# Bias strip refresh moved ahead within the vector engine's loop, with the PSUM bias table shifted by three columns

A Trainium2 kernel in Tile, reviewed for correctness before it was run.

## The reference

~~~python
import numpy as np
def setup_inputs():
    B, H, S = (2, 8, 2112)
    max_rel = 16
    return {'logits': np.random.randn(B, H, S, S).astype(np.float32), 'rel_bias': np.random.randn(H, 2 * max_rel + 1).astype(np.float32)}
def reference(logits, rel_bias):
    B, H, S, _ = logits.shape
    max_rel = 16
    pos = np.arange(S)
    rel = pos[:, None] - pos[None, :]
    rel_clipped = np.clip(rel, -max_rel, max_rel) + max_rel
    bias = rel_bias[:, rel_clipped].copy()
    logits = logits + bias[None, :, :, :]
    logits = logits - logits.max(axis=-1, keepdims=True)
    exp = np.exp(logits)
    return (exp / exp.sum(axis=-1, keepdims=True)).astype(np.float32)
import numpy as _np_drawn
_drawn = setup_inputs
def setup_inputs():
    _np_drawn.random.seed(92544728)
    return _drawn()
~~~

## The kernel before

This version passed the check below.

~~~python
from contextlib import ExitStack
import concourse.bass as bass
import concourse.tile as tile
from concourse import bass_utils, mybir
from concourse._compat import with_exitstack
FP32 = mybir.dt.float32
I32 = mybir.dt.int32
EXP = mybir.ActivationFunctionType.Exp
ALU = mybir.AluOpType
ENG = mybir.EngineType
@with_exitstack
def kernel_body(
    ctx: ExitStack,
    tc: tile.TileContext,
    logits: bass.AP,
    rel_bias: bass.AP,
    out: bass.AP,
):
    nc = tc.nc
    P = 128
    B, H, S, S2 = logits.shape
    assert S == S2
    MR = 16
    W = 2 * MR + 1
    ROWS = B * H * S // P
    PB = S // ROWS
    assert ROWS * P == B * H * S and PB * ROWS == S and PB == H == 8
    R = 6
    NBUF = 4
    STEP = R * NBUF
    HALF = R // 2
    N = (ROWS - 2 * HALF) // R + 2
    LOOP = (N - 2) // NBUF * STEP
    assert ROWS == (N - 2) * R + 2 * HALF and N % NBUF == 1
    MW = S + ROWS - 1
    FW = S + STEP - 1
    BIG = 3.0e38
    LOW, PAD = 32, 2560
    io = ctx.enter_context(tc.tile_pool(name="io", bufs=1))
    X = [io.tile([P, R * S], FP32, tag=f"X{b}", name=f"X{b}") for b in range(NBUF)]
    F = io.tile([P, FW], FP32, tag="F", name="F")
    rbS = io.tile([P, W], FP32, tag="rbS", name="rbS")
    nmax = io.tile([P, STEP], FP32, tag="nmax", name="nmax")
    tot = io.tile([P, STEP], FP32, tag="tot", name="tot")
    rec = io.tile([P, STEP], FP32, tag="rec", name="rec")
    ip = io.tile([P, 3, PB], I32, tag="ip", name="ip")
    ps = ctx.enter_context(tc.tile_pool(name="ps", bufs=1, space=bass.MemoryType.PSUM))
    M = ps.tile([P, 4096], FP32, tag="M", name="M")
    def view(t, offset, dims):
        return bass.AP(tensor=t.tensor, offset=t.offset + offset, ap=[[list(t.ap[0])[0], P]] + dims)
    def rows(t, j, n):
        return bass.AP(tensor=t.tensor, offset=t.offset + j * S, ap=[[ROWS * S, P], [1, n * S]])
    with tc.tile_critical(no_gpsimd_drain=True):
        ld = [nc.alloc_semaphore(f"ld{b}") for b in range(NBUF)]
        st = [nc.alloc_semaphore(f"st{b}") for b in range(NBUF)]
        added = nc.alloc_semaphore("added")
        expd = nc.alloc_semaphore("expd")
        scaled = nc.alloc_semaphore("scaled")
        inv = nc.alloc_semaphore("inv")
        rb = nc.alloc_semaphore("rb")
        idx = nc.alloc_semaphore("idx")
        dve = nc.alloc_semaphore("dve")
        even = nc.alloc_semaphore("even")
        landed = tc.alloc_semaphore("landed")
        def take(eng, sem, n):
            eng.wait_ge(sem, n).then_inc(sem, -n)
        def load(j, b, n=R):
            nc.sync.dma_start(out=X[b][:, 0 : n * S], in_=rows(logits, j, n)).then_inc(ld[b], 16)
        def store(j, b, n=R, sem=None):
            take(nc.scalar, scaled, n)
            nc.scalar.dma_start(out=rows(out, j, n), in_=X[b][:, 0 : n * S]).then_inc(sem or st[b], 16)
        v = nc.vector
        done = [0]
        def then(ins):
            done[0] += 1
            ins.then_inc(dve, 1)
        def settle():
            v.wait_ge(dve, done[0])
        then(v.memset(F[:, 0 : H * W], 0.0))
        nc.scalar.wait_ge(dve, 1)
        nc.scalar.dma_start(
            out=bass.AP(tensor=F.tensor, offset=F.offset, ap=[[PB * list(F.ap[0])[0], P // PB], [1, H * W]]),
            in_=bass.AP(
                tensor=rel_bias.tensor, offset=rel_bias.offset, ap=[[0, P // PB], [1, H * W]]
            ),
        ).then_inc(rb, 16)
        load(0, 0, HALF)
        pad = X[NBUF - 1]
        nc.sync.dma_start(
            out=bass.AP(tensor=pad.tensor, offset=pad.offset + LOW * list(pad.ap[0])[0],
                        ap=[[4 * list(pad.ap[0])[0], 15], [1, PAD]]),
            in_=bass.AP(tensor=logits.tensor, offset=logits.offset + (LOW * ROWS + HALF + (NBUF - 2) * R) * S,
                        ap=[[4 * ROWS * S, 15], [1, PAD]]),
        ).then_inc(even, 16)
        for n in range(1, NBUF - 1):
            load(HALF + (n - 1) * R, n)
        take(nc.sync, even, 16)
        load(HALF + (NBUF - 2) * R, NBUF - 1)
        nc.gpsimd.iota(ip[:, 0], pattern=[[0, PB]], base=0, channel_multiplier=1).then_inc(idx, 1)
        nc.gpsimd.iota(ip[:, 2], pattern=[[1, PB]], base=0, channel_multiplier=0).then_inc(idx, 1)
        SC = H * W
        mask = [F[:, SC + i * PB : SC + (i + 1) * PB] for i in range(9)]
        dp, dh, eq, hm, gt, le, lt, ra, rz = mask
        Q = 32
        RB, RT, RC, RW = [SC + 9 * PB + 2 * Q * i for i in range(4)]
        then(v.memset(F[:, RB : RB + 2 * Q], 0.0))
        v.wait_ge(idx, 2)
        then(v.tensor_scalar(out=ip[:, 1], in0=ip[:, 0], scalar1=3, scalar2=7,
                             op0=ALU.logical_shift_right, op1=ALU.bitwise_and))
        settle()
        then(v.tensor_tensor(out=dh, in0=ip[:, 1], in1=ip[:, 2], op=ALU.subtract))
        then(v.tensor_scalar(out=ip[:, 0], in0=ip[:, 0], scalar1=7, scalar2=None, op0=ALU.bitwise_and))
        settle()
        then(v.tensor_tensor(out=dp, in0=ip[:, 0], in1=ip[:, 2], op=ALU.subtract))
        then(v.tensor_scalar(out=hm, in0=dh, scalar1=0.0, scalar2=None, op0=ALU.is_equal))
        settle()
        for m, op in ((eq, ALU.is_equal), (gt, ALU.is_gt), (le, ALU.is_le), (lt, ALU.is_lt)):
            then(v.tensor_scalar(out=m, in0=dp, scalar1=0.0, scalar2=None, op0=op))
        v.wait_ge(rb, 16)
        settle()
        then(v.tensor_tensor(
            out=view(F, 0, [[W, H], [1, W]]), in0=view(F, 0, [[W, H], [1, W]]),
            in1=view(F, SC + 3 * PB, [[1, H], [0, W]]), op=ALU.mult))
        settle()
        then(v.tensor_reduce(out=F[:, RB : RB + W], in_=view(F, 0, [[1, W], [W, H]]),
                             axis=mybir.AxisListType.X, op=ALU.add))
        settle()
        then(v.transpose(out=F[:, RT : RT + 2 * Q], in_=F[:, RB : RB + 2 * Q]))
        settle()
        then(v.tensor_copy(out=view(F, RC, [[Q, 2], [PB, Q // PB], [1, PB]]),
                           in_=view(F, RT, [[Q, 2], [PB, Q // PB], [0, PB]])))
        settle()
        then(v.transpose(out=F[:, RW : RW + 2 * Q], in_=F[:, RC : RC + 2 * Q]))
        settle()
        then(v.tensor_copy(out=rbS[:, :], in_=F[:, RW : RW + W]))
        settle()
        low, high = rbS[:, W - 1 : W], rbS[:, 0:1]
        then(v.tensor_scalar(out=ra, in0=gt, scalar1=low, scalar2=None, op0=ALU.mult))
        then(v.tensor_scalar(out=rz, in0=gt, scalar1=low, scalar2=None, op0=ALU.mult))
        then(v.tensor_tensor(
            out=view(F, 0, [[W, PB], [1, W]]), in0=view(F, SC + 2 * PB, [[1, PB], [0, W]]),
            in1=view(rbS, W - 1, [[0, PB], [-1, W]]), op=ALU.mult))
        settle()
        then(v.scalar_tensor_tensor(out=ra, in0=le, scalar=high, in1=ra, op0=ALU.mult, op1=ALU.add))
        then(v.scalar_tensor_tensor(out=rz, in0=lt, scalar=high, in1=rz, op0=ALU.mult, op1=ALU.add))
        settle()
        U = ROWS - 1 - MR
        then(v.tensor_tensor(
            out=view(M, U, [[ROWS, PB], [1, W]]), in0=view(F, 0, [[W, PB], [1, W]]),
            in1=view(F, SC + 8 * PB, [[1, PB], [0, W]]), op=ALU.add))
        then(v.tensor_copy(out=view(M, U + W, [[ROWS, PB], [1, ROWS - W]]),
                           in_=view(F, SC + 7 * PB, [[1, PB], [0, ROWS - W]])))
        then(v.tensor_copy(out=M[:, 0:U], in_=low.to_broadcast([P, U])))
        then(v.tensor_copy(out=M[:, U + PB * ROWS : MW], in_=high.to_broadcast([P, MW - U - PB * ROWS])))
        settle()
        def strip(j):
            v.tensor_copy(out=F[:, :], in_=M[:, bass.ds(ROWS - STEP - j, FW)]).then_inc(dve, 1)
        def add(b, bias, n=R):
            take(v, ld[b], 16)
            for r in range(n):
                x = X[b][:, r * S : (r + 1) * S]
                v.tensor_tensor_reduce(
                    out=x, in0=x, in1=bias(r), scale=-1.0, scalar=BIG,
                    op0=ALU.add, op1=ALU.min, accum_out=nmax[:, b * R + r : b * R + r + 1],
                ).then_inc(added, 1)
        def part(r0):
            return lambda r: F[:, STEP - 1 - r0 - r : STEP - 1 - r0 - r + S]
        def exps(b, n=R):
            for r in range(n):
                x = X[b][:, r * S : (r + 1) * S]
                take(nc.scalar, added, 1)
                nc.scalar.activation(
                    out=x, in_=x, func=EXP, scale=-1.0, bias=nmax[:, b * R + r : b * R + r + 1],
                    accum_out=tot[:, b * R + r : b * R + r + 1],
                ).then_inc(expd, 1)
        def scale(b, n=R):
            for r0 in range(0, n, HALF):
                c = b * R + r0
                take(v, expd, HALF)
                v.reciprocal(out=rec[:, c : c + HALF], in_=tot[:, c : c + HALF]).then_inc(inv, 1)
                take(v, inv, 1)
                for r in range(r0, r0 + HALF):
                    x = X[b][:, r * S : (r + 1) * S]
                    v.tensor_scalar_mul(out=x, in0=x, scalar1=rec[:, b * R + r : b * R + r + 1]).then_inc(scaled, 1)
        v.sem_inc(dve, -done[0])
        add(0, lambda r: M[:, ROWS - 1 - r : ROWS - 1 - r + S], HALF)
        scale(0, HALF)
        with nc.Fori(HALF, HALF + LOOP - STEP + 1, STEP, engines=[ENG.DVE]) as j:
            strip(j)
            take(v, dve, 1)
            for i in range(NBUF):
                add((i + 1) % NBUF, part(i * R))
                scale((i + 1) % NBUF)
        strip(ROWS - STEP)
        take(v, dve, 1)
        for i in range(NBUF):
            n = R if i < NBUF - 1 else HALF
            add((i + 1) % NBUF, part(HALF + i * R), n)
            scale((i + 1) % NBUF, n)
        exps(0, HALF)
        store(0, 0, HALF)
        with nc.Fori(HALF, HALF + LOOP - STEP + 1, STEP, engines=[ENG.Activation]) as j:
            for i in range(NBUF):
                exps((i + 1) % NBUF)
                store(j + i * R, (i + 1) % NBUF)
        for i in range(NBUF):
            n = R if i < NBUF - 1 else HALF
            exps((i + 1) % NBUF, n)
            store(HALF + LOOP + i * R, (i + 1) % NBUF, n, None if i < NBUF - 1 else landed)
        first = HALF + (NBUF - 1) * R
        with nc.Fori(first, first + LOOP - STEP + 1, STEP, engines=[ENG.SP]) as j:
            for b in range(NBUF):
                take(nc.sync, st[b], 16)
                load(j + b * R, b)
        take(nc.sync, st[0], 16)
        load(ROWS - HALF, 0, HALF)
        for b in range(1, NBUF):
            take(nc.sync, st[b], 16)
    nc.sync.wait_ge(landed, nc.sync.to_reg(16), synchronizes=[nc.sync.lower_ap(out)])
_INS = ['logits', 'rel_bias']
_OUTS = [((2, 8, 2112, 2112), 'float32')]
def kernel(**inputs):
    import numpy as _np
    import concourse.bacc as _bacc
    import concourse.tile as _tile
    from concourse import mybir as _mybir
    from concourse.bass_utils import run_bass_kernel_spmd as _run
    nc = _bacc.Bacc("TRN2", target_bir_lowering=False, num_devices=1)
    arrays, args = {}, []
    for name in _INS:
        a = _np.ascontiguousarray(inputs[name])
        if a.dtype.kind in "iu":
            a = a.astype(_np.int64)
        arrays[f"in_{name}_dram"] = a
        args.append(nc.dram_tensor(f"in_{name}_dram", a.shape, _mybir.dt.from_np(a.dtype), kind="ExternalInput").ap())
    for i, (shape, dtype) in enumerate(_OUTS):
        dt = _mybir.dt.from_np(_np.dtype(dtype))
        args.append(nc.dram_tensor(f"out_{i}_dram", shape, dt, kind="ExternalOutput").ap())
    with _tile.TileContext(nc) as tc:
        kernel_body(tc, *args)
    r = _run(nc, [arrays], core_ids=[0])
    got = tuple(r.results[0][f"out_{i}_dram"] for i in range(len(_OUTS)))
    return got[0]
~~~

## The change

The vector engine copies a 24-row window of the Toeplitz bias table from PSUM into the SBUF strip `F` once per loop trip. This version makes that copy one trip early, right after the last adds that use the old strip and before the scaling that waits for the exponentials, so the copy fills time in which the vector engine would wait. The table in `M` moves up by `HALF` columns with extra low-side padding, so the last prefetched window starts at column 0 and the tail can use the same `part(i * R)` indexing as the loop.

~~~diff
--- before.py
+++ after.py
@@ -143,19 +143,19 @@
         settle()
         then(v.scalar_tensor_tensor(out=ra, in0=le, scalar=high, in1=ra, op0=ALU.mult, op1=ALU.add))
         then(v.scalar_tensor_tensor(out=rz, in0=lt, scalar=high, in1=rz, op0=ALU.mult, op1=ALU.add))
         settle()
-        U = ROWS - 1 - MR
+        U = HALF + ROWS - 1 - MR
         then(v.tensor_tensor(
             out=view(M, U, [[ROWS, PB], [1, W]]), in0=view(F, 0, [[W, PB], [1, W]]),
             in1=view(F, SC + 8 * PB, [[1, PB], [0, W]]), op=ALU.add))
         then(v.tensor_copy(out=view(M, U + W, [[ROWS, PB], [1, ROWS - W]]),
                            in_=view(F, SC + 7 * PB, [[1, PB], [0, ROWS - W]])))
         then(v.tensor_copy(out=M[:, 0:U], in_=low.to_broadcast([P, U])))
-        then(v.tensor_copy(out=M[:, U + PB * ROWS : MW], in_=high.to_broadcast([P, MW - U - PB * ROWS])))
+        then(v.tensor_copy(out=M[:, U + PB * ROWS : HALF + MW], in_=high.to_broadcast([P, HALF + MW - U - PB * ROWS])))
         settle()
         def strip(j):
-            v.tensor_copy(out=F[:, :], in_=M[:, bass.ds(ROWS - STEP - j, FW)]).then_inc(dve, 1)
+            v.tensor_copy(out=F[:, :], in_=M[:, bass.ds(HALF + ROWS - STEP - j, FW)]).then_inc(dve, 1)
         def add(b, bias, n=R):
             take(v, ld[b], 16)
             for r in range(n):
                 x = X[b][:, r * S : (r + 1) * S]
@@ -182,21 +182,22 @@
                 for r in range(r0, r0 + HALF):
                     x = X[b][:, r * S : (r + 1) * S]
                     v.tensor_scalar_mul(out=x, in0=x, scalar1=rec[:, b * R + r : b * R + r + 1]).then_inc(scaled, 1)
         v.sem_inc(dve, -done[0])
-        add(0, lambda r: M[:, ROWS - 1 - r : ROWS - 1 - r + S], HALF)
+        add(0, lambda r: M[:, HALF + ROWS - 1 - r : HALF + ROWS - 1 - r + S], HALF)
+        strip(HALF)
         scale(0, HALF)
         with nc.Fori(HALF, HALF + LOOP - STEP + 1, STEP, engines=[ENG.DVE]) as j:
-            strip(j)
             take(v, dve, 1)
             for i in range(NBUF):
                 add((i + 1) % NBUF, part(i * R))
+                if i == NBUF - 1:
+                    strip(j + STEP)
                 scale((i + 1) % NBUF)
-        strip(ROWS - STEP)
         take(v, dve, 1)
         for i in range(NBUF):
             n = R if i < NBUF - 1 else HALF
-            add((i + 1) % NBUF, part(HALF + i * R), n)
+            add((i + 1) % NBUF, part(i * R), n)
             scale((i + 1) % NBUF, n)
         exps(0, HALF)
         store(0, 0, HALF)
         with nc.Fori(HALF, HALF + LOOP - STEP + 1, STEP, engines=[ENG.Activation]) as j:
~~~

## The check

The check is the build for the chip, then a run in the instruction-level simulator with its race detector on. The run must end, and the outputs must be finite and agree with the reference within bounds. The ways it can end:

A. it passes
B. a data race: two accesses to the same memory (SBUF, PSUM or DRAM) that nothing orders, a PSUM bank conflict among them
C. a semaphore race: a wait that different increments can meet, or an increment or clear that is not ordered with a wait and can change what the wait sees
D. deadlock or hang: instructions wait on each other for ever, whether the build finds the cycle, the simulator stops, or the run times out
E. NaN or inf turns up in an output or on the way
F. wrong values: finite, but they differ from the reference by more than the check allows
G. a read of memory that was never written or still holds another tile's data, or an access out of bounds
H. the build refuses the kernel: no space, an operand or instruction that the hardware rules do not allow, or a check of the builder such as low-precision accumulation
I. the chip stops the program with an error

## The review, before the run

Sizes: ROWS = 264, PB = 8, STEP = 24, HALF = 3, LOOP = 240, MW = 2375, FW = 2135. The vector loop runs j = 3, 27, …, 219, which is ten trips.

**Table shift.** `U = HALF + ROWS - 1 - MR` = 250.
- The low fill covers columns 0–249 and the eight blocks cover 250–2361.
- The high fill covers 2362–2377, which is 16 columns, as before.
- Every column that is read is written, and the three new leading columns hold `low`, correct for larger relative distances.
- The first `add` reads up to 3 + 263 + 2112 = 2378, exactly the filled width. `M` has 4096 columns.

**Window indices.** `strip(j)` starts at column 267 - 24 - j.
- `strip(HALF)` reads 240–2374.
- `strip(j + STEP)` starts at 219 - j, which runs from 216 down to 0 on the last trip, so it never goes negative.
- `F[STEP - 1 - r]` is then `M[HALF + ROWS - 1 - (j + r)]`, the right row.
- The tail uses the window for row 243 = HALF + LOOP. `part(i * R)` therefore gives rows 243–263, and the old extra `HALF` offset is rightly gone.

**Semaphore `dve`.** Preparation makes 26 increments, `settle()` waits for all of them, and `v.sem_inc(dve, -done[0])` returns the count to zero.
- The strips then add 1 + 10 and the takes remove 10 + 1.
- Each take precedes the next strip in the vector queue, so at most one count is outstanding and no later increment can satisfy an earlier wait.
- ACT's early `wait_ge(dve, 1)` comes before its DMA into `F`. The vector engine waits for that DMA on `rb` before it clears, so the clear is ordered.

**Read-after-write on `F`.** Each strip is followed by `take(v, dve, 1)` before the next adds read it. `scale`, which now sits between them, touches only `X`, `tot` and `rec`. Writes by successive strips are separated by the same take.

**First strip.** `strip(HALF)` overwrites the scratch area of `F`. All preparation accesses are closed by the last `settle()`, and the rel_bias DMA by `rb`. `M` is only read from there on, by the vector engine alone, so no bank conflict arises.

**Write-after-read on `F`, the least trusted place.** Previously the strip followed `scale(0)`, whose `take(v, expd, HALF)` proves through `added` and ACT that the last adds have finished. Now `strip(j + STEP)` directly follows six `tensor_tensor_reduce` instructions that read `F`, with no wait between.
- Only the adds of i = 3 are exposed. Those of i = 0–2 are closed by their own `scale`.
- Both sides are on the vector engine. The Trainium skill's PSUM page describes that queue as strict FIFO, and its VectorE page reports stale data for a same-engine read after a write, which is the opposite direction.
- A later instruction in one streaming pipe does not write before an earlier one has consumed its inputs.
- The remaining risk is a detector that demands a semaphore even for this direction. The earlier code has no unsynchronised pair of this kind to settle the question.

**Progress.** `added`, `expd`, `scaled`, `inv`, `ld` and `st` keep their counts and order. The strip waits on nothing, so it cannot close a cycle with ACT or SP.

**Build, space and numerics.** Tile sizes are unchanged. `j + STEP` is ordinary register arithmetic like `j + i * R` in the stores. A bounds analysis that took j = 220 as reachable would see offset -1, but the exclusive end is 220, so the maximum is 219. The arithmetic on the data is the same.

Chances: A 0.66, B 0.24, C 0.02, D 0.01, E 0.01, F 0.02, G 0.02, H 0.02, I 0.00.

Forecast: A

## The result

The version failed with a data race.

~~~text
RaceCondition: Single-core race (core 0)
WRITE(F_62) without proper synchronization with prior op READ(F_62) which is DVE instruction #98, but this WRITE is only synchronized with DVE instructions through #94.
Prior Instruction I-201 : DVE TENSOR_TENSOR_REDUCE_ADD_MIN out=[dt.float32@X0_58_set:[[12672, 128], [1, 2112]], dt.float32@nmax_64_set:[[24, 128], [1, 1]]] in=[dt.float32@X0_58_set:[[12672, 128], [1, 2112]], dt.float32@F_62_set+5:[[2135, 128], [1, 2112]], 300000000000000000000000000000000000000, -1] isa_opcode=174 verify=True op_name=TENSOR_TENSOR_REDUCE_ADD_MIN rd1_en=True subdim=0 shape=CustomDveShape.TTSS imm2=0.0 row=1 perf_max=0 stateful=False 
Current Instruction I-207 : DVE TensorCopy out=[dt.float32@F_62_set:[[2135, 128], [1, 2135]]] in=[dt.float32@M_71_set:R[DVE_tmp_479][[4096, 128], [1, 2135]]]  update:S[dve]++1
~~~

## The repair

A later version passed the same check. Against the failing version:

~~~diff
--- before.py
+++ after.py
@@ -190,9 +190,8 @@
             take(v, dve, 1)
             for i in range(NBUF):
                 add((i + 1) % NBUF, part(i * R))
-                if i == NBUF - 1:
-                    strip(j + STEP)
                 scale((i + 1) % NBUF)
+            strip(j + STEP)
         take(v, dve, 1)
         for i in range(NBUF):
             n = R if i < NBUF - 1 else HALF
~~~

## Why

The fault is where the new strip copy sits in the vector loop:

`add((i + 1) % NBUF, part(i * R))`
`if i == NBUF - 1:`
`strip(j + STEP)`
`scale((i + 1) % NBUF)`

At i = 3, six `tensor_tensor_reduce` instructions read windows of `F`. The `tensor_copy` in `strip` then writes all 2135 columns of `F`. No wait of the vector engine stands between them.

The message fits this pair exactly. `part(18)` with r = 0 starts at column STEP - 1 - 18 - 0 = 5, which is the `F_62_set+5` of the prior instruction. Its output in `X0` at column 0 of `nmax` is buffer (3 + 1) % 4 = 0, row 0. So I-201 is the first add of i = 3. Five more adds follow as I-202 to I-206, and I-207 is the strip. The tail issues the first three of these adds again at i = 3, but no strip follows them, so the pair is the one inside the loop.

The bound #94 fits too. Leaving the semaphore instructions out of the count, the instructions just before I-201 are the end of the scaling for i = 2: one `reciprocal` and three `tensor_scalar_mul`. If I-201 is #98, the multiplies are #95 to #97 and the reciprocal is #94. The last wait that proves a vector instruction complete is that half's `take(v, inv, 1)`, which waits for the reciprocal. The `take(v, ld[b], 16)` before the adds of i = 3 waits for a load and proves nothing newer about the vector engine. Reads from #98 on are therefore unproven when the strip writes.

The message gives no loop trip. Counting from the start, with each accumulating reduce taken as two instructions, the first trip's I-201 also comes out as number 98. That way of counting is an inference.

In the version before, the strip came after a complete `scale`. That function runs `take(v, expd, HALF)` twice for six rows. Each `expd` follows an exponential, and each exponential follows `take(nc.scalar, added, 1)`, which an add increments. When `scale` has passed its second take, all six adds are known to be complete. The change put the strip ahead of that proof.

The repair deletes the two lines at i = 3 and puts `strip(j + STEP)` after the loop over i, behind `scale(0)`. The chain add, `added`, exponential, `expd`, `scale` now orders every read of `F` before the write. This adds real ordering and does not merely quiet the check. The price is the intended overlap: the loop's strip again comes after the scaling, as in the version before, only on the other side of the loop's back edge.

The rest of the change has nothing to do with the fault and stays in the repaired version. The last trip prefetches row 243. Without the shift of `M` by `HALF`, that window would start at 264 - 24 - 243 = -3; with it, it starts at 0. The tail's `part(i * R)` matches. The early `strip(HALF)` before `scale(0, HALF)` also stays: the first adds read `M` rather than `F`, and the last `settle()` closed the preparation's accesses to `F`.

A wait placed between the i = 3 adds and the strip, on a semaphore of its own (not `added`, which ACT counts down), might also satisfy the check (not run). The evidence does not settle whether it would keep any overlap worth having.

## On a chip

Nothing shown measures a Vector write overtaking an earlier Vector read. The Trainium skill's VectorE page reports stale data only for a read after a write, and its PSUM page calls the queue strict FIFO. Five more adds stand between the reported read and the write, but they are no margin for the whole hazard: the sixth add also reads `F` and directly precedes the strip. Whether a chip would show harm is not settled; only the checker's objection is established.

## The review in hindsight

The review found the exact place, the exact six instructions and the missing wait, called it the place of least trust, and gave B 0.24. It still forecast A.

The step that went wrong is "A later instruction in one streaming pipe does not write before an earlier one has consumed its inputs." The evidence does not show it false on a chip, but no line or page was given for it, and the forecast let it outweigh the next bullet, which named the risk that the detector demands a semaphore. The VectorE page says that a held instruction starts only when every earlier one has finished and that one not held starts earlier, so issue order alone does not prove completion.

The review also wrote "The earlier code has no unsynchronised pair of this kind to settle the question" and treated that as neutral. It was a warning. In the version that passed, the vector engine's overwrites of `F` after its own reads are separated by a wait: `settle()` stands between the `tensor_reduce` that reads the start of `F` and the later `tensor_tensor` that overwrites it, and a full `scale` stands before each strip that follows adds reading `F`. The change made the first pair without such a wait, and the check is defined by accesses that nothing orders.

The remaining checks on the table shift, the window indices, the `dve` counts and the first strip agree with the repair, which leaves all of them in place.

## What to carry to other kernels

When an instruction is hoisted past a wait, list every ordering that the wait supplied, including those that run through another engine and back. Here a round trip through ACT proved that the vector engine's own reads had finished.
In this hand-synchronised code the race detector reported a write after a read, both on the vector engine, because no semaphore proved the read complete, so queue order was not enough to pass.
For a prefetch into a single buffer, find every reader of the old contents and the waits that cover them before placing the overwrite.
